# A change to a kernel

A Trainium2 kernel in Tile. Each change is traced through the code before it is run; then its result is given, and at the end why.

## The inputs

From the reference program:

~~~python
D_MODEL = 1024
BATCH = 1
SEQ = 512
DEPTH = 2
EPS = 1e-6
ROPE_THETA = 500000.0
Q_BLOCK = 128
D_FF = 2816
NEG_BIG = -1e30
FORCE_SCORE = 1e9
A_HEADS = 6
A_Q_RANK = 192
A_KV_RANK = 128
A_NOPE = 64
A_ROPE = 32
A_V = 64
B_HEADS = 6
B_KV_GROUPS = 2
B_HPG = B_HEADS // B_KV_GROUPS
B_DH = 64
B_ROT = B_DH // 4
CMP_LEN = 32
CMP_STRIDE = 16
SLC_LEN = 64
SLC_TOPN = 16
WINDOW = 512
C_HEADS = 4
C_DH = 32
C_ROT = C_DH // 4
MIX_WIDTH = A_HEADS * A_V + B_HEADS * B_DH + C_HEADS * 2 * C_DH
A_COLS = A_Q_RANK + A_KV_RANK + A_ROPE
B_COLS = B_HEADS * B_DH + 6 * B_KV_GROUPS * B_DH + 3 * B_HEADS
C_COLS = 3 * C_HEADS * 2 * C_DH
IN_COLS = A_COLS + B_COLS + C_COLS
kernel_name = 'hybrid_mla_nsa_diffattn_macaron'
~~~

The reference program's inputs, by name, type and shape:

~~~text
x: float32 [1, 512, 1024]
positions: int32 [1, 512]
ffn1_norm: float32 [2, 1024]
ffn1_wg: float32 [2, 1024, 2816]
ffn1_wu: float32 [2, 1024, 2816]
ffn1_wd: float32 [2, 2816, 1024]
mix_norm: float32 [2, 1024]
w_in: float32 [2, 1024, 2290]
mla_q_norm: float32 [2, 192]
mla_kv_norm: float32 [2, 128]
mla_w_uq: float32 [2, 192, 576]
mla_w_ukv: float32 [2, 128, 768]
nsa_pe_k: float32 [2, 32, 64]
nsa_pe_v: float32 [2, 32, 64]
nsa_phi_k1: float32 [2, 2048, 64]
nsa_phi_k2: float32 [2, 64, 64]
nsa_phi_v1: float32 [2, 2048, 64]
nsa_phi_v2: float32 [2, 64, 64]
diff_lq1: float32 [2, 32]
diff_lk1: float32 [2, 32]
diff_lq2: float32 [2, 32]
diff_lk2: float32 [2, 32]
diff_sub_norm: float32 [2, 64]
w_out: float32 [2, 1024, 1024]
ffn2_norm: float32 [2, 1024]
ffn2_wg: float32 [2, 1024, 2816]
ffn2_wu: float32 [2, 1024, 2816]
ffn2_wd: float32 [2, 2816, 1024]
final_norm: float32 [1024]
~~~

## The kernel

This version passes the check below. Lines that stand in the diff are not repeated here, as marked.

~~~python
import math
from contextlib import ExitStack
import concourse.bass as bass
import concourse.tile as tile
from concourse import mybir
from concourse._compat import with_exitstack
F32 = mybir.dt.float32
F32R = mybir.dt.float32r
BF16 = mybir.dt.bfloat16
I32 = mybir.dt.int32
AF = mybir.ActivationFunctionType
ALU = mybir.AluOpType
AX = mybir.AxisListType
P = 128
T = 512
NT = T // P
D = 1024
KD = D // P
DFF = 2816
# ... lines 20 to 25 stand in the diff
C_SCALE = 32.0 ** -0.5
INV_A = [float.fromhex(v) for v in (
    "0x1.0000000000000p+0", "0x1.c2ef780000000p-2", "0x1.8d27600000000p-3", "0x1.5dc95a0000000p-4",
    "0x1.3411900000000p-5", "0x1.0f53860000000p-6", "0x1.ddee9e0000000p-8", "0x1.a4ee400000000p-9",
    "0x1.72ba420000000p-10", "0x1.46831a0000000p-11", "0x1.1f91f00000000p-12", "0x1.fa8b860000000p-14",
    "0x1.be21880000000p-15", "0x1.88ec200000000p-16", "0x1.5a0f4e0000000p-17", "0x1.30c94e0000000p-18")]
INV_B = [float.fromhex(v) for v in (
    "0x1.0000000000000p+0", "0x1.8d27600000000p-3", "0x1.3411900000000p-5", "0x1.ddee9e0000000p-8",
    "0x1.72ba420000000p-10", "0x1.1f91f00000000p-12", "0x1.be21880000000p-15", "0x1.5a0f4e0000000p-17")]
INV_C = [float.fromhex(v) for v in (
    "0x1.0000000000000p+0", "0x1.3411900000000p-5", "0x1.72ba420000000p-10", "0x1.be21880000000p-15")]
T_POS = [(0, 0), (1, 0), (2, 0), (1, 384)]
C_ID, C_ONE, C_BLK, C_MSK, C_CM, C_C01, C_FRQ, C_SGN, C_END = 0, 128, 256, 384, 512, 640, 768, 771, 774
@with_exitstack
def tile_hybrid_trunk(ctx: ExitStack, tc: tile.TileContext, I, out, dbg=None):
# ... lines 41 to 47 stand in the diff
    sp = ctx.enter_context(tc.tile_pool(name="sp", bufs=1))
    pp = ctx.enter_context(tc.tile_pool(name="pp", bufs=1, space=bass.MemoryType.PSUM))
    dp = ctx.enter_context(tc.tile_pool(name="dp", bufs=1, space=bass.MemoryType.DRAM))
    uid = [0]
# ... lines 52 to 61 stand in the diff
        return sp.tile(list(shape), dt, tag=tag, name=nm(tag), bufs=bufs)
    def f32(ap):
        return ap.bitcast(F32) if ap.dtype == F32R else ap
    def split(src, hi, lo, scale=None):
        if scale is None:
            sc.copy(hi, src)
            ve.tensor_tensor(lo, src, f32(hi), op=ALU.subtract)
        else:
# ... lines 70 to 76 stand in the diff
        return hl
    def move(dst, src):
        sy.dma_start(f32(dst), f32(src))
    PASS = ((0, 0), (0, 1), (1, 0))
    def mm3(ps, pairs, first=True, last=True):
        n = len(pairs)
# ... lines 83 to 89 stand in the diff
        sc.activation(y, ms, AF.Ln)
        sc.activation(y, y, AF.Exp, scale=-0.5)
# ... lines 92 to 98 stand in the diff
    sy.dma_start(cst, I["consts"])
    ident = cst[:, C_ID:C_ID + P]
    ones = cst[:, C_ONE:C_ONE + P]
    blk = cst[:, C_BLK:C_BLK + P]
    cmask = cst[:, C_CM:C_CM + P].rearrange("p (i c) -> p i c", i=NT)
    c01 = cst[:, C_C01:C_C01 + P].rearrange("p (i c) -> p i c", i=NT)
    idb = cp.tile([P, P], BF16, name="idb")
    mskb = cp.tile([P, P], BF16, name="mskb")
    gp.tensor_copy(idb, ident)
# ... lines 108 to 143 stand in the diff
        for k in range(KD):
            t = btile()
            split(x[k], t[:, 0], t[:, 1], gains[:, gi, k:k + 1])
            hl.append(t)
            sq = tmp()
            sc.activation(sq, x[k], AF.Square)
            if acc is None:
                acc = sq
# ... lines 152 to 160 stand in the diff
        hs = []
        for f in range(KF):
# ... lines 163 to 169 stand in the diff
                pss.append(pj)
            if rs is None:
# ... lines 172 to 178 stand in the diff
            ht = btile()
# ... lines 180 to 186 stand in the diff
                mm3(py, [((lambda a, k=k, w=w: w[:, a, k * P:(k + 1) * P]),
                          (lambda b, k=k, c0=c0: hs[c0 + k][:, b])) for k in range(n)],
                    first=c0 == 0, last=c0 + n == KF)
            ve.scalar_tensor_tensor(x[m], py, 0.5, x[m], op0=ALU.mult, op1=ALU.add)
    SWAP16 = [(i + 16) % 32 for i in range(32)]
    SWAP8 = [i + 8 if i < 8 else i - 8 if i < 16 else i for i in range(32)]
    SWAP4 = [i + 4 if i < 4 else i - 4 if i < 8 else i for i in range(32)]
    def rope(dst, src, cos, sin, swap):
        sw = tmp()
        r0, r1 = dst[1]
        ve.stream_shuffle(sw[r0:r1], src, swap)
        ve.tensor_tensor(dst[0][r0:r1], src, cos[r0:r1], op=ALU.mult)
        gp.tensor_tensor(sw[r0:r1], sw[r0:r1], sin[r0:r1], op=ALU.mult)
        gp.tensor_tensor(dst[0][r0:r1], dst[0][r0:r1], sw[r0:r1], op=ALU.add)
    def tables(g, by=None):
        t = btile(F32)
        for j in range(2):
            sy.dma_start(t[:, j], tabs[g, j])
            if by is not None:
                gp.tensor_tensor(t[:, j], t[:, j], by, op=ALU.mult)
        return t[:, 0], t[:, 1]
    def to_natural(vt):
        ps = psum("s")
        for i in range(NT):
            pe.transpose(ps[:, i * P:(i + 1) * P], vt[:, i * P:(i + 1) * P], ident)
        v = btile(shape=(P, NT, 2, P))
        p4 = ps.rearrange("p (i h d) -> p i h d", i=NT, h=2)
        split(p4, v[:, :, :, 0:64], v[:, :, :, 64:128])
        return v
    def scores(passes):
        b, c = btile(F32), tmp()
        pn = [b[:, 0, 0:128], c[:, 0:256], b[:, 0, 128:512], b[:, 1]]
        sm = small([P, NT], "sm", bufs=4)
        for i in range(NT):
            n = (i + 1) * P
            ps = psum("s")
            for j, (q, k) in enumerate(passes):
                pe.matmul(ps[:, :n], q[:, i * P:n], k[:, :n], start=j == 0, stop=False)
            pe.matmul(ps[:, n - P:n], idb, mskb, start=False, stop=True)
            nmx = small([P, 1], "nmx", bufs=8)
            ve.reduce_max(nmx, ps[:, :n], axis=AX.X, negate=True)
# ... lines 228 to 234 stand in the diff
                bb, c = T_POS[j]
                if bb != b:
                    continue
                for i in range(j, NT):
                    o = c + (i - j) * P
                    pe.transpose(banks[b][:, o:o + P], pn[i][:, j * P:(j + 1) * P], ident)
            n = 2 * P if b == 2 else T
            split(banks[b][:, :n], pt[b][:, 0, :n], pt[b][:, 1, :n])
        return pt
    def weigh(po, pt, v, h, first, last):
        for j in reversed(range(NT)):
            b, c = T_POS[j]
            n = T - j * P
            f = first and j == NT - 1
            skip = first
            if f:
                pe.matmul(po[:, j * P:], v[:, j, h], pt[b][:, 0, c:c + n], start=True, stop=False, skip_group_check=skip)
            pe.matmul(po[:64, j * P:], v[:, j, h, 0:64], pt[b][:, 1, c:c + n], start=False, stop=False, skip_group_check=skip)
# ... lines 253 to 390 stand in the diff
            split(pt, ph[:, 0], ph[:, 1])
            xk = []
            xt = wp.tile([P, 2, WPAD], F32R, tag="whl", name=nm("whl"), bufs=3)
            for j in range(2):
                k = xt[:, j].rearrange("p (g n) -> p g n", g=2)
                for g in range(2):
                    move(k[0:64, g, 0:T], hl[64 * g:64 * g + 64, j])
                    move(k[0:64, g, T:], ph[:, j])
                    move(k[64:128, g, 0:T - 8], hl[64 * g:64 * g + 64, j, 8:])
                    move(k[64:128, g, T:T + 24], ph[:, j, 8:])
                xk.append(k.rearrange("p g (n b) -> p g n b", b=16))
            w = weights(phi[l])
            pj = psum("m")
            p3 = pj[:, :68].rearrange("p (g n) -> p g n", g=2)
            mm3(p3, [((lambda a, b=b: w[:, a, b * P:(b + 1) * P]), (lambda a, b=b: xk[a][:, :, :, b])) for b in range(8)])
            y1 = small([64, 2, 34], "y1", bufs=1)
            sc.copy(y1, p3[64:128])
            bias = small([64, 1], "cb")
            ve.tensor_tensor(bias, p3[0:64, 0, 32:33], y1[:, 0, 33:34], op=ALU.add)
            z = small([64, 2, 32], "cz", bufs=1)
            gp.memset(z, 0.0)
            ve.scalar_tensor_tensor(z[:, :, 0:31], p3[0:64, :, 0:31], bias, y1[:, :, 1:32], op0=ALU.add, op1=ALU.add)
            e = small([64, 2, 32], "ce", bufs=1)
            sc.activation(e, z, AF.Exp, scale=-1.0)
            ve.tensor_scalar(e, e, 1.0, None, op0=ALU.add)
            ve.reciprocal(e, e)
            ve.tensor_tensor(z, z, e, op=ALU.mult)
            zh = small([64, 2, 64], "czh", F32R)
            split(z.rearrange("p g c -> p (g c)"), zh[:, 0], zh[:, 1])
            return zh
        zk = compress(8, I["phi_k1"], I["pe_k"])
        zv = compress(9, I["phi_v1"], I["pe_v"])
        p2h = weights(I["phi2"][l], 64, 192)
        pj = psum("m")
        mm3(pj[:, :64], [((lambda a: p2h[:64, a, 0:128]), (lambda b: zk[:, b]))])
        kc = small([P, 2, 2, 32], "kc", F32R, bufs=1)
        split(pj[:, :64].rearrange("p (g c) -> p g c", g=2), kc[:, 0], kc[:, 1])
        pj = psum("m")
        for g in range(2):
            mm3(pj[:32, 64 * g:64 * g + 64], [((lambda a: zv[:, a, 32 * g:32 * g + 32]), (lambda b: p2h[:64, b, 128:192]))])
        vc = small([32, 2, P], "vc", F32R, bufs=1)
        split(pj[:32, :P].rearrange("p (g d) -> p g d", g=2), vc[:, :, 0:64], vc[:, :, 64:128])
        vca = small([P, 6, P], "vca", F32R, bufs=1)
        gp.memset(f32(vca), 0.0)
# ... lines 435 to 452 stand in the diff
            mx = small([P, 2, 6], "cmx")
            ve.reduce_max(mx, t4, axis=AX.X)
            ve.tensor_tensor(t4, t4, mx.unsqueeze(3).broadcast_to([P, 2, 6, 32]), op=ALU.subtract)
            sc.activation(t[:, :384], t[:, :384], AF.Exp)
            ve.reduce_sum(mx, t4, axis=AX.X)
            ve.reciprocal(mx, mx)
            gc = gate[:, i0:i0 + 2, 0:18].rearrange("p i (h b) -> p i h b", b=3)[:, :, :, 0]
            ve.tensor_tensor(mx, mx, gc, op=ALU.mult)
            gp.tensor_tensor(t4, t4, c01[:, i0:i0 + 2].unsqueeze(2).broadcast_to([P, 2, 6, 32]), op=ALU.mult)
            gp.tensor_tensor(t4, t4, mx.unsqueeze(3).broadcast_to([P, 2, 6, 32]), op=ALU.mult)
            for i in range(2):
                o = (i0 + i) * P
                pe.transpose(cb[0][:, o:o + P], t[:, i * 192:i * 192 + P], ident)
# ... lines 466 to 572 stand in the diff
        if dbg == "mix" and l == 0:
            break
        ffn(l, 3 * l + 2, I["ffn2_gu"], I["ffn2_d"])
    if dbg:
        for k in range(KD):
            sy.dma_start(out[:, k], x[k])
        return
    acc = None
    for k in range(KD):
        sq = tmp()
        sc.activation(sq, x[k], AF.Square)
        if acc is not None:
            gp.tensor_tensor(sq, sq, acc, op=ALU.add)
        acc = sq
    ps = psum("m")
    pe.matmul(ps, ones, acc, start=True, stop=True)
    rs = rsqrt(ps, 1.0 / D)
    for k in range(KD):
        o = tmp()
        ve.scalar_tensor_tensor(o, x[k], gains[:, 3 * L, k:k + 1], rs, op0=ALU.mult, op1=ALU.mult)
        sy.dma_start(out[:, k], o)
def _consts():
    import numpy as np
    c = np.zeros((P, C_END), np.float32)
    i = np.arange(P)
    c[:, C_ID:C_ID + P] = np.eye(P)
    c[:, C_ONE:C_ONE + P] = 1.0
    c[:, C_BLK:C_BLK + P] = (i[:, None] // 64 == i[None, :] // 64)
    c[:, C_MSK:C_MSK + P] = np.where(i[None, :] > i[:, None], -1e30, 0.0)
    for t in range(NT):
        q = t * P + i[:, None]
        j = np.arange(32)[None, :]
        ok = (16 * j + 31 <= q) & (j < 31)
        c[:, C_CM + 32 * t:C_CM + 32 * t + 32] = np.where(ok, 0.0, -1e30)
        c[:, C_C01 + 32 * t:C_C01 + 32 * t + 32] = ok
    for g, (inv, per) in enumerate(((INV_A, 32), (INV_B, 64), (INV_C, 32))):
        n = len(inv)
        for p in range(P):
            r = p % per
            if r < 2 * n:
                c[p, C_FRQ + g] = inv[r % n]
                c[p, C_SGN + g] = -1.0 if r < n else 1.0
    return c
def _lay(inputs):
    import numpy as np
    v = {k: np.asarray(a) for k, a in inputs.items()}
    o = {"consts": _consts()}
    o["xT"] = v["x"][0].T.reshape(KD, P, T).transpose(1, 0, 2)
    o["positions"] = v["positions"]
    g = [v[n][l] for l in range(L) for n in ("ffn1_norm", "mix_norm", "ffn2_norm")] + [v["final_norm"]]
    o["gains"] = np.stack(g).reshape(3 * L + 1, KD, P).transpose(2, 0, 1)
    for f in ("ffn1", "ffn2"):
        w = np.stack([v[f + "_wg"], v[f + "_wu"]], 1)
        o[f + "_gu"] = w.reshape(L, 2, KD, P, KF, P).transpose(0, 4, 1, 3, 2, 5).reshape(L, KF, 2, P, KD * P)
        o[f + "_d"] = v[f + "_wd"].reshape(L, KF, P, KD, P).transpose(0, 3, 2, 1, 4).reshape(L, KD, P, KF * P)
    B, C = 352, 352 + 1170
    cols = list(range(0, 128)) + list(range(128, 192)) + list(range(320, 352))
# ... lines 630 to 636 stand in the diff
    w = np.concatenate([wi[:, :, cols], wi[:, :, gates], pad, wi[:, :, rest]], 2)
    o["w_in"] = w.reshape(L, KD, P, 18, P).transpose(0, 3, 2, 1, 4).reshape(L, 18, P, KD * P)
    zero = np.zeros((L, 64), np.float32)
    o["mla_g"] = np.stack([v["mla_q_norm"][:, :P], np.concatenate([v["mla_q_norm"][:, P:], zero], 1), v["mla_kv_norm"]], 2)
    uq = v["mla_w_uq"].reshape(L, 192, 6, 96)
    o["w_uq"] = np.concatenate([uq[..., :64].reshape(L, 192, 384), uq[..., 64:].reshape(L, 192, 192)], 2)
    kvw = v["mla_w_ukv"].reshape(L, P, 6, 2, 64)
    o["w_ukv"] = kvw.transpose(0, 1, 3, 2, 4).reshape(L, P, 768)
    for n in "kv":
        ph = v[f"nsa_phi_{n}1"].reshape(L, 2, 2, 8, 64, 64)
        o[f"phi_{n}1"] = ph.transpose(0, 2, 4, 3, 1, 5).reshape(L, P, 8 * P)
        o[f"pe_{n}"] = v[f"nsa_pe_{n}"].transpose(0, 2, 1)
# ... lines 649 to 655 stand in the diff
def kernel(**inputs):
    import numpy as _np
    import concourse.bacc as _bacc
    import concourse.tile as _tile
    from concourse import mybir as _mybir
    from concourse.bass_utils import run_bass_kernel_spmd as _run
    nc = _bacc.Bacc("TRN2", target_bir_lowering=False, num_devices=1)
    arrays, args = {}, {}
    for name, a in _lay(inputs).items():
        arrays[f"in_{name}_dram"] = a
        args[name] = nc.dram_tensor(f"in_{name}_dram", a.shape, _mybir.dt.from_np(a.dtype), kind="ExternalInput").ap()
    out = nc.dram_tensor("out_0_dram", (P, KD, T), F32, kind="ExternalOutput").ap()
    with _tile.TileContext(nc) as tc:
        tile_hybrid_trunk(tc, args, out)
    r = _run(nc, [arrays], core_ids=[0])
    got = r.results[0]["out_0_dram"]
    return _np.ascontiguousarray(got.transpose(1, 0, 2).reshape(D, T).T[None])
~~~

## The check

Each version is built for the chip and then run in the instruction-level simulator with its race detector on. The run must end, and the outputs must be finite and agree with the reference within bounds. A version can fail by a data race, a semaphore race, a deadlock, NaN or inf, wrong values, a read of memory that it has not written, or a refusal by the build. The simulator fills memory that was never written with NaN and refuses most reads of bytes that still belong to an earlier tile. Tile gives a tile its slot at its first write; tiles of one tag take their slots in the order in which the code first writes them, while other ready work may be reordered; a deadlock over slots is found when the kernel is built.

## Change 1, to the kernel above

~~~diff
--- before.py
+++ after.py
@@ -20,6 +20,7 @@
 KF = DFF // P
 L = 2
 EPS = 1e-6
+NB = 35
 WPAD = 2 * (T + 32)
 A_SCALE = 96.0 ** -0.5
 B_SCALE = 64.0 ** -0.5
@@ -41,7 +42,6 @@
     nc = tc.nc
     pe, ve, sc, gp, sy = nc.tensor, nc.vector, nc.scalar, nc.gpsimd, nc.sync
     cp = ctx.enter_context(tc.tile_pool(name="cp", bufs=1))
-    xp = ctx.enter_context(tc.tile_pool(name="xp", bufs=1))
     wp = ctx.enter_context(tc.tile_pool(name="wp", bufs=1))
     bp = ctx.enter_context(tc.tile_pool(name="bp", bufs=1))
     tp = ctx.enter_context(tc.tile_pool(name="tp", bufs=1))
@@ -52,10 +52,15 @@
     def nm(s):
         uid[0] += 1
         return f"{s}_{uid[0]}"
-    def psum(tag, shape=(P, T)):
-        return pp.tile(list(shape), F32, tag=tag, name=nm("ps" + tag), bufs={"m": 3, "s": 3, "o": 2}[tag])
+    BANKS = {"m": 2, "s": 3, "t": 2, "o": 1}
+    ALL = "mstmstso"
+    turn = [0]
+    def psum(tags, shape=(P, T)):
+        turn[0] += 1
+        tag = tags[turn[0] % len(tags)]
+        return pp.tile(list(shape), F32, tag=tag, name=nm("ps" + tag), bufs=BANKS[tag])
     def btile(dt=F32R, shape=(P, 2, T)):
-        return bp.tile(list(shape), dt, tag="b", name=nm("b"), bufs=30)
+        return bp.tile(list(shape), dt, tag="b", name=nm("b"), bufs=NB)
     def tmp(dt=F32, shape=(P, T)):
         return tp.tile(list(shape), dt, tag="t", name=nm("t"), bufs=7)
     def small(shape, tag, dt=F32, bufs=2):
@@ -70,7 +75,7 @@
             sc.mul(hi, src, scale)
             ve.scalar_tensor_tensor(lo, src, scale, f32(hi), op0=ALU.mult, op1=ALU.subtract)
     def weights(src, rows=P, cols=8 * P):
-        raw = wp.tile([P, 8 * P], F32, tag="raw", name=nm("raw"), bufs=3)
+        raw = wp.tile([P, 8 * P], F32, tag="raw", name=nm("raw"), bufs=2)
         sy.dma_start(raw[:rows, :cols], src)
         hl = wp.tile([P, 2, WPAD], F32R, tag="whl", name=nm("whl"), bufs=3)
         split(raw[:rows, :cols], hl[:rows, 0, :cols], hl[:rows, 1, :cols])
@@ -83,7 +88,7 @@
         for k, (w, x) in enumerate(pairs):
             for j, (a, b) in enumerate(PASS):
                 pe.matmul(ps, w(a), x(b), start=first and k == 0 and j == 0, stop=last and k == n - 1 and j == 2)
-    def rsqrt(ps, mul, out_scale=None, extra=None):
+    def rsqrt(ps, mul, r=None):
         ms = tmp()
         ve.tensor_scalar(ms, ps, mul, EPS, op0=ALU.mult, op1=ALU.add)
         y = tmp()
@@ -92,7 +97,7 @@
         a = tmp()
         ve.scalar_tensor_tensor(a, y, -0.5, y, op0=ALU.mult, op1=ALU.mult)
         ve.tensor_tensor(a, a, ms, op=ALU.mult)
-        r = small([P, T], "rstd", bufs=3)
+        r = small([P, T], "rstd", bufs=3) if r is None else r
         ve.scalar_tensor_tensor(r, a, 1.5, y, op0=ALU.add, op1=ALU.mult)
         return r
     cst = cp.tile([P, C_END], F32, name="cst")
@@ -108,36 +113,41 @@
     gp.tensor_copy(mskb, cst[:, C_MSK:C_MSK + P])
     gains = cp.tile([P, 3 * L + 1, KD], F32, name="gains")
     sy.dma_start(gains, I["gains"])
-    x = []
-    for k in range(KD):
-        t = xp.tile([P, T], F32, name=f"x{k}")
-        sy.dma_start(t, I["xT"][:, k])
-        x.append(t)
-    pos_i = tmp(I32)
-    sy.dma_start(pos_i, I["positions"].broadcast_to([P, T]))
-    pos = tmp()
-    ve.tensor_copy(pos, pos_i)
+    x = [None] * KD
+    xs = dp.tile([P, KD, T], F32, name="xs")
+    def load_x(src):
+        for k in range(0, KD, 2):
+            t = btile(F32)
+            for j in range(2):
+                sy.dma_start(t[:, j], src[:, k + j])
+                x[k + j] = t[:, j]
+    load_x(I["xT"])
     tabs = dp.tile([3, 2, P, T], F32, name="tabs")
-    for g in range(3):
-        ang, n, r = tmp(), tmp(), tmp()
-        ve.tensor_scalar(ang, pos, cst[:, C_FRQ + g:C_FRQ + g + 1], None, op0=ALU.mult)
-        ve.tensor_scalar(n, ang, 1.0 / (2 * math.pi), 12582912.0, op0=ALU.mult, op1=ALU.add)
-        ve.tensor_scalar(n, n, -12582912.0, None, op0=ALU.add)
-        c1 = 6.28125
-        c2 = float.fromhex("0x1.fb4p-10")
-        c3 = 2 * math.pi - c1 - c2
-        ve.scalar_tensor_tensor(r, n, -c1, ang, op0=ALU.mult, op1=ALU.add)
-        ve.scalar_tensor_tensor(r, n, -c2, r, op0=ALU.mult, op1=ALU.add)
-        ve.scalar_tensor_tensor(r, n, -c3, r, op0=ALU.mult, op1=ALU.add)
-        ve.tensor_scalar(r, r, 3.1415925, -3.1415925, op0=ALU.min, op1=ALU.max)
-        s, h = tmp(), tmp()
-        sc.activation(s, r, AF.Sin)
-        sc.activation(h, r, AF.Sin, scale=0.5)
-        ve.tensor_scalar(s, s, cst[:, C_SGN + g:C_SGN + g + 1], None, op0=ALU.mult)
-        ve.tensor_tensor(h, h, h, op=ALU.mult)
-        ve.tensor_scalar(h, h, -2.0, 1.0, op0=ALU.mult, op1=ALU.add)
-        sy.dma_start(tabs[g, 0], h)
-        sy.dma_start(tabs[g, 1], s)
+    def rotary():
+        pos_i = tmp(I32)
+        sy.dma_start(pos_i, I["positions"].broadcast_to([P, T]))
+        pos = tmp()
+        ve.tensor_copy(pos, pos_i)
+        for g in range(3):
+            ang, n, r = tmp(), tmp(), tmp()
+            ve.tensor_scalar(ang, pos, cst[:, C_FRQ + g:C_FRQ + g + 1], None, op0=ALU.mult)
+            ve.tensor_scalar(n, ang, 1.0 / (2 * math.pi), 12582912.0, op0=ALU.mult, op1=ALU.add)
+            ve.tensor_scalar(n, n, -12582912.0, None, op0=ALU.add)
+            c1 = 6.28125
+            c2 = float.fromhex("0x1.fb4p-10")
+            c3 = 2 * math.pi - c1 - c2
+            ve.scalar_tensor_tensor(r, n, -c1, ang, op0=ALU.mult, op1=ALU.add)
+            ve.scalar_tensor_tensor(r, n, -c2, r, op0=ALU.mult, op1=ALU.add)
+            ve.scalar_tensor_tensor(r, n, -c3, r, op0=ALU.mult, op1=ALU.add)
+            ve.tensor_scalar(r, r, 3.1415925, -3.1415925, op0=ALU.min, op1=ALU.max)
+            s, h = tmp(), tmp()
+            sc.activation(s, r, AF.Sin)
+            sc.activation(h, r, AF.Sin, scale=0.5)
+            ve.tensor_scalar(s, s, cst[:, C_SGN + g:C_SGN + g + 1], None, op0=ALU.mult)
+            ve.tensor_tensor(h, h, h, op=ALU.mult)
+            ve.tensor_scalar(h, h, -2.0, 1.0, op0=ALU.mult, op1=ALU.add)
+            sy.dma_start(tabs[g, 0], h)
+            sy.dma_start(tabs[g, 1], s)
     def norm_in(gi):
         hl = []
         acc = None
@@ -152,9 +162,10 @@
             else:
                 gp.tensor_tensor(sq, sq, acc, op=ALU.add)
                 acc = sq
-        ps = psum("m")
+        ps = psum("o")
         pe.matmul(ps, ones, acc, start=True, stop=True)
         return hl, ps
+    last_silu = [None]
     def ffn(l, gi, wgu, wd):
         xg, ps = norm_in(gi)
         rs = None
@@ -163,7 +174,7 @@
             w2 = [weights(wgu[l, f, j]) for j in range(2)]
             pss = []
             for j in range(2):
-                pj = psum("m")
+                pj = psum(ALL)
                 wj = w2[j]
                 mm3(pj, [((lambda a, k=k, wj=wj: wj[:, a, k * P:(k + 1) * P]),
                           (lambda b, k=k: xg[k][:, b])) for k in range(KD)])
@@ -172,7 +183,7 @@
                 rs = rsqrt(ps, 1.0 / D)
             g = tmp()
             ve.tensor_tensor(g, pss[0], rs, op=ALU.mult)
-            sc.activation(g, g, AF.Silu)
+            last_silu[0] = sc.activation(g, g, AF.Silu)
             u = tmp()
             ve.tensor_tensor(u, pss[1], rs, op=ALU.mult)
             gp.tensor_tensor(u, u, g, op=ALU.mult)
@@ -180,7 +191,7 @@
             split(u, ht[:, 0], ht[:, 1])
             hs.append(ht)
         for m in range(KD):
-            py = psum("m")
+            py = psum(ALL)
             for c0 in range(0, KF, 8):
                 n = min(8, KF - c0)
                 w = weights(wd[l, m, :, c0 * P:(c0 + n) * P], cols=n * P)
@@ -228,7 +239,7 @@
             sc.activation(pn[i], ps[:, :n], AF.Exp, bias=nmx, accum_out=sm[:, i:i + 1])
         return pn, sm
     def turned(pn):
-        banks = [psum("s") for _ in range(3)]
+        banks = [psum("t") for _ in range(3)]
         pt = [btile(), btile(), tmp(F32R, (P, 2, 2 * P))]
         for b in range(3):
             for j in range(NT):
@@ -253,138 +264,136 @@
             if not f:
                 pe.matmul(po[:, j * P:], v[:, j, h], pt[b][:, 0, c:c + n], start=False, stop=last and j == 0, skip_group_check=skip)
     def fold(po, dst, s):
-        t = tmp()
-        sc.copy(t[64 * s:64 * s + 64], po[64:128])
-        ve.tensor_tensor(dst[64 * s:64 * s + 64], po[0:64], t[64 * s:64 * s + 64], op=ALU.add)
+        d = dst[64 * s:64 * s + 64]
+        sc.copy(d, po[64:128])
+        ve.tensor_tensor(d, po[0:64], d, op=ALU.add)
+    def scale_rows(pn, f):
+        for i in range(NT):
+            if i < 2:
+                gp.tensor_scalar(pn[i], pn[i], f[:, i:i + 1], None, op0=ALU.mult)
+            else:
+                ve.tensor_scalar(pn[i], pn[i], f[:, i:i + 1], None, op0=ALU.mult)
     def mix(l):
         xg, ps = norm_in(3 * l + 1)
+        for k in range(KD):
+            sy.dma_start(xs[:, k], x[k])
         win = I["w_in"]
         rs = [None]
+        with tc.issue_after(last_silu[0].ins):
+            table_set = sc.preload_act_table_set("natural_log_exp_and_others")
         def project(c):
             w = weights(win[l, c])
             pj = psum("m")
             mm3(pj, [((lambda a, k=k: w[:, a, k * P:(k + 1) * P]), (lambda b, k=k: xg[k][:, b])) for k in range(KD)])
             if rs[0] is None:
-                rs[0] = rsqrt(ps, 1.0 / D)
+                with tc.issue_after(table_set.ins):
+                    rs[0] = rsqrt(ps, 1.0 / D)
             return pj
-        ot = []
+        def scaled(pj, by):
+            t = tmp()
+            ve.tensor_tensor(t, pj, by, op=ALU.mult)
+            return t
+        def halves(t, scale=None, n=P):
+            hl = btile()
+            split(t[:n], hl[:n, 0], hl[:n, 1], scale if scale is None or isinstance(scale, float) else scale[:n])
+            return hl
         mg = small([P, 3], "mg")
         sy.dma_start(mg, I["mla_g"][l])
-        ca = []
-        for c in range(3):
-            pj = project(c)
-            t = tmp()
-            ve.tensor_tensor(t, pj, rs[0], op=ALU.mult)
-            ca.append(t)
-        n1 = 64
-        sq = [tmp() for _ in range(3)]
-        ca_hl = []
-        for c, n in ((0, P), (1, n1), (2, P)):
-            sc.activation(sq[c][:n], ca[c][:n], AF.Square)
-            t = btile()
-            split(ca[c][:n], t[:n, 0], t[:n, 1], mg[:n, c:c + 1])
-            ca_hl.append(t)
-        pq = psum("m")
+        ca_hl, sq = [], []
+        for c, n in ((0, P), (1, 64), (2, P)):
+            t = scaled(project(c), rs[0])
+            q = tmp()
+            sc.activation(q[:n], t[:n], AF.Square)
+            sq.append(q)
+            ca_hl.append(halves(t, mg[:, c:c + 1], n))
+            if c == 1:
+                gps = psum("o")
+                for i in range(NT):
+                    pe.transpose(gps[:, i * 32:(i + 1) * 32], t[96:128, i * P:(i + 1) * P], ident[96:128, 96:128])
+                gate = small([P, NT, 32], "gate", bufs=1)
+                gf = gate.rearrange("p i c -> p (i c)")
+                sc.activation(gf, gps[:, :P], AF.Exp, scale=-1.0)
+                ve.tensor_scalar(gf, gf, 1.0, None, op0=ALU.add)
+                ve.reciprocal(gf, gf)
+                cosa, sina = tables(0)
+                kpe = tmp()
+                rope((kpe, (64, 96)), t[64:96], cosa, sina, SWAP16)
+                kp = btile()
+                split(kpe[64:96], kp[64:96, 0], kp[64:96, 1])
+        pq = psum("o")
         pe.matmul(pq, ones, sq[0], start=True, stop=False)
-        pe.matmul(pq, ones[:n1], sq[1][:n1], start=False, stop=True)
-        pk = psum("m")
-        pe.matmul(pk, ones, sq[2], start=True, stop=True)
+        pe.matmul(pq, ones[:64], sq[1][:64], start=False, stop=True)
         rq = rsqrt(pq, 1.0 / 192)
         ve.tensor_scalar(rq, rq, A_SCALE, None, op0=ALU.mult)
+        pk = psum("o")
+        pe.matmul(pk, ones, sq[2], start=True, stop=True)
         rk = rsqrt(pk, 1.0 / P)
-        gps = psum("m")
-        for i in range(NT):
-            pe.transpose(gps[:, i * 32:(i + 1) * 32], ca[1][96:128, i * P:(i + 1) * P], ident[96:128, 96:128])
-        gate = small([P, NT, 32], "gate", bufs=1)
-        gf = gate.rearrange("p i c -> p (i c)")
-        sc.activation(gf, gps[:, :P], AF.Exp, scale=-1.0)
-        ve.tensor_scalar(gf, gf, 1.0, None, op0=ALU.add)
-        ve.reciprocal(gf, gf)
-        cosa, sina = tables(0)
-        kpe = tmp()
-        rope((kpe, (64, 96)), ca[1][64:96], cosa, sina, SWAP16)
-        kp = btile()
-        split(kpe[64:96], kp[64:96, 0], kp[64:96, 1])
-        gp.tensor_tensor(cosa, cosa, rq, op=ALU.mult)
-        gp.tensor_tensor(sina, sina, rq, op=ALU.mult)
-        wq0 = weights(I["w_uq"][l, :P], P, 576)
-        wq1 = weights(I["w_uq"][l, P:], 64, 576)
-        wkv = weights(I["w_ukv"][l], P, 768)
-        def up_q(pj, c0, n):
-            mm3(pj, [((lambda a: wq0[:, a, c0:c0 + n]), (lambda b: ca_hl[0][:, b])),
-                     ((lambda a: wq1[:64, a, c0:c0 + n]), (lambda b: ca_hl[1][:64, b]))])
-        qr = []
-        for c0, n in ((384, P), (512, 64)):
-            pj = psum("m")
-            up_q(pj[:n], c0, n)
+        cosc, sinc = tables(2, rs[0])
+        dl = small([P, 4, 32], "dl", bufs=1)
+        sy.dma_start(dl, I["diff_l"][l:l + 1].broadcast_to([P, 4, 32]))
+        dn = small([P, 1], "dn")
+        sy.dma_start(dn, I["sub_norm"][l])
+        lam0 = 0.8 - 0.6 * math.exp(-0.3 * l)
+        ve.tensor_tensor(dl[:, 0:2], dl[:, 0:2], dl[:, 2:4], op=ALU.mult)
+        le = small([P, 2], "le")
+        ve.reduce_sum(le, dl[:, 0:2], axis=AX.X)
+        sc.activation(le, le, AF.Exp)
+        nlam = small([P, 1], "nlam")
+        ve.tensor_tensor(nlam, le[:, 1:2], le[:, 0:1], op=ALU.subtract)
+        ve.tensor_scalar(nlam, nlam, -lam0, None, op0=ALU.add)
+        ve.tensor_scalar(dn, dn, 1.0 - lam0, None, op0=ALU.mult)
+        cq, ck, cv = [], [], []
+        for c in range(12, 16):
             t = tmp()
-            rope((t, (0, n)), pj[:n], cosa, sina, SWAP16)
-            hl = btile()
-            split(t[:n], hl[:n, 0], hl[:n, 1])
-            qr.append(hl)
-        for a in range(3):
-            pj = psum("m")
-            up_q(pj, a * P, P)
-            t = tmp()
-            ve.tensor_tensor(t, pj, rq, op=ALU.mult)
-            qn = btile()
-            split(t, qn[:, 0], qn[:, 1])
-            pj = psum("m")
-            mm3(pj, [((lambda c: wkv[:, c, a * P:(a + 1) * P]), (lambda b: ca_hl[2][:, b]))])
-            t = tmp()
-            ve.tensor_tensor(t, pj, rk, op=ALU.mult)
-            kn = btile()
-            split(t, kn[:, 0], kn[:, 1])
-            pj = psum("m")
-            mm3(pj, [((lambda c: wkv[:, c, 384 + a * P:384 + (a + 1) * P]), (lambda b: ca_hl[2][:, b]))])
-            t = tmp()
-            ve.tensor_tensor(t, pj, rk, op=ALU.mult)
-            v = to_natural(t)
+            rope((t, (0, P)), project(c), cosc, sinc, SWAP4)
+            (cq if c < 14 else ck).append(halves(t, C_SCALE if c < 14 else None))
+        for a in range(2):
+            cv.append(to_natural(scaled(project(16 + a), rs[0])))
+        ot = []
+        for a in range(2):
             of = tmp()
             for s in range(2):
-                h = 2 * a + s
-                q, k = btile(), btile()
-                r = qr[h // 4]
-                move(q[0:64], qn[64 * s:64 * s + 64])
-                move(q[64:96], r[32 * (h % 4):32 * (h % 4) + 32])
-                move(k[0:64], kn[64 * s:64 * s + 64])
-                move(k[64:96], kp[64:96])
-                pn, sm = scores([(q[:96, b], k[:96, c]) for c, b in PASS])
-                ve.reciprocal(sm, sm)
-                for i in range(NT):
-                    gp.tensor_scalar(pn[i], pn[i], sm[:, i:i + 1], None, op0=ALU.mult)
-                pt = turned(pn)
+                pns = []
+                for m in range(2):
+                    r = 32 * (2 * s + m)
+                    b = btile()
+                    for j, (kj, qj) in enumerate(PASS):
+                        move(b[32 * j:32 * j + 32, 0], cq[a][r:r + 32, qj])
+                        move(b[32 * j:32 * j + 32, 1], ck[a][r:r + 32, kj])
+                    pn, sm = scores([(b[:96, 0], b[:96, 1])])
+                    ve.reciprocal(sm, sm)
+                    pns.append((pn, sm))
+                (p1, s1), (p2, s2) = pns
+                ve.tensor_scalar(s2, s2, nlam, None, op0=ALU.mult)
+                for j in range(NT):
+                    sc.mul(p2[j], p2[j], s2[:, j:j + 1])
+                    ve.scalar_tensor_tensor(p1[j], p1[j], s1[:, j:j + 1], p2[j], op0=ALU.mult, op1=ALU.add)
+                pt = turned(p1)
                 po = psum("o")
-                weigh(po, pt, v, s, True, True)
+                weigh(po, pt, cv[a], s, True, True)
                 fold(po, of, s)
-            o = btile()
-            split(of, o[:, 0], o[:, 1])
-            ot.append(o)
+            q = tmp()
+            sc.activation(q, of, AF.Square)
+            pj = psum("m")
+            pe.matmul(pj, blk, q, start=True, stop=True)
+            r = rsqrt(pj, 1.0 / 64, tmp())
+            ve.tensor_tensor(of, of, r, op=ALU.mult)
+            ot.append(halves(of, dn))
         cosb, sinb = tables(1, rs[0])
         def project_b(c):
-            pj = project(c)
             t = tmp()
-            rope((t, (0, P)), pj, cosb, sinb, SWAP8)
+            rope((t, (0, P)), project(c), cosb, sinb, SWAP8)
             return t
         qs = []
         for i in range(3):
-            t = project_b(3 + i)
-            hl = btile()
-            split(t, hl[:, 0], hl[:, 1], B_SCALE)
+            hl = halves(project_b(3 + i), B_SCALE)
             q = btile()
-            for g in range(2):
+            for s in range(2):
                 for j in range(2):
-                    move(q[64 * j:64 * j + 64, g], hl[64 * g:64 * g + 64, j])
-            qs.append(q)
+                    move(q[64 * j:64 * j + 64, s], hl[64 * s:64 * s + 64, j])
+                qs.append(q[:, s])
         def compress(c, phi, pe_t):
-            if c == 8:
-                t = project_b(c)
-            else:
-                pj = project(c)
-                t = tmp()
-                ve.tensor_tensor(t, pj, rs[0], op=ALU.mult)
-            hl = btile()
-            split(t, hl[:, 0], hl[:, 1])
+            hl = halves(project_b(c) if c == 8 else scaled(project(c), rs[0]))
             pt = small([64, 32], "pe", bufs=1)
             sy.dma_start(pt, pe_t[l])
             ph = small([64, 2, 32], "peh", F32R, bufs=1)
@@ -435,18 +444,28 @@
         for h in range(6):
             r = 32 * (h % 4)
             move(vca[r:r + 32, h], vc[:, h // 3])
+        kk, vv = [], []
+        for c in range(2):
+            hl = halves(project_b(6 + c))
+            kg = []
+            for g in range(2):
+                k = btile()
+                for s in range(2):
+                    move(k[64 * s:64 * s + 64], hl[64 * g:64 * g + 64])
+                kg.append(k)
+            kk.append(kg)
+        for c in range(2):
+            vv.append(to_natural(scaled(project(10 + c), rs[0])))
         pca = [btile(), btile()]
-        cb = [psum("o"), psum("o")]
+        cb = [psum("t"), psum("t")]
         for i0 in (0, 2):
             pj = psum("m")
             p4 = pj[:, :384].rearrange("p (i h c) -> p i h c", i=2, h=6)
             for i in range(2):
                 for h in range(6):
-                    g = h // 3
-                    ii = i0 + i
-                    q = qs[h % 3][:, g, ii * P:(ii + 1) * P]
-                    pe.matmul(p4[:, i, h], q, kc[:, 0, g], start=True, stop=False)
-                    pe.matmul(p4[:, i, h], q, kc[:, 1, g], start=False, stop=True)
+                    q = qs[h][:, (i0 + i) * P:(i0 + i + 1) * P]
+                    pe.matmul(p4[:, i, h], q, kc[:, 0, h // 3], start=True, stop=False)
+                    pe.matmul(p4[:, i, h], q, kc[:, 1, h // 3], start=False, stop=True)
             t = tmp()
             t4 = t[:, :384].rearrange("p (i h c) -> p i h c", i=2, h=6)
             ve.tensor_tensor(t4, p4, cmask[:, i0:i0 + 2].unsqueeze(2).broadcast_to([P, 2, 6, 32]), op=ALU.add)
@@ -466,107 +485,80 @@
                 pe.transpose(cb[1][:64, o:o + P], t[:, i * 192 + P:i * 192 + 192], ident)
         split(cb[0], pca[0][:, 0], pca[0][:, 1])
         split(cb[1][:64], pca[1][:64, 0], pca[1][:64, 1])
-        kk, vv = [], []
-        for c in range(2):
-            t = project_b(6 + c)
-            hl = btile()
-            split(t, hl[:, 0], hl[:, 1])
-            kg = []
-            for g in range(2):
-                k = btile()
-                for s in range(2):
-                    move(k[64 * s:64 * s + 64], hl[64 * g:64 * g + 64])
-                kg.append(k)
-            kk.append(kg)
-            pj = project(10 + c)
+        cosa, sina = tables(0, rq)
+        wq0 = weights(I["w_uq"][l, :P], P, 576)
+        wq1 = weights(I["w_uq"][l, P:], 64, 576)
+        def up_q(pj, c0, n):
+            mm3(pj, [((lambda a: wq0[:, a, c0:c0 + n]), (lambda b: ca_hl[0][:, b])),
+                     ((lambda a: wq1[:64, a, c0:c0 + n]), (lambda b: ca_hl[1][:64, b]))])
+        qr, qn = [], []
+        for c0, n in ((384, P), (512, 64)):
+            pj = psum("m")
+            up_q(pj[:n], c0, n)
             t = tmp()
-            ve.tensor_tensor(t, pj, rs[0], op=ALU.mult)
-            vv.append(to_natural(t))
-        for i in range(3):
-            of = tmp()
-            for g in range(2):
-                h = 3 * g + i
-                po = psum("o")
-                n = P if h < 4 else 64
-                pa = pca[h // 4]
-                pe.matmul(po, vca[:n, h], pa[:n, 0], start=True, stop=False)
-                pe.matmul(po[:64], vca[:n, h, 0:64], pa[:n, 1], start=False, stop=False)
-                for c in range(2):
-                    pn, sm = scores([(qs[i][:, g], kk[c][g][:, j]) for j in range(2)])
-                    ve.reciprocal(sm, sm)
-                    ve.tensor_tensor(sm, sm, gate[:, :, 3 * h + 1 + c], op=ALU.mult)
-                    for j in range(NT):
-                        gp.tensor_scalar(pn[j], pn[j], sm[:, j:j + 1], None, op0=ALU.mult)
-                    pt = turned(pn)
-                    weigh(po, pt, vv[c], g, False, c == 1)
-                fold(po, of, g)
-            o = btile()
-            split(of, o[:, 0], o[:, 1])
-            ot.append(o)
-        cosc, sinc = tables(2, rs[0])
-        dl = small([P, 4, 32], "dl", bufs=1)
-        sy.dma_start(dl, I["diff_l"][l:l + 1].broadcast_to([P, 4, 32]))
-        dn = small([P, 1], "dn")
-        sy.dma_start(dn, I["sub_norm"][l])
-        lam0 = 0.8 - 0.6 * math.exp(-0.3 * l)
-        ve.tensor_tensor(dl[:, 0:2], dl[:, 0:2], dl[:, 2:4], op=ALU.mult)
-        le = small([P, 2], "le")
-        ve.reduce_sum(le, dl[:, 0:2], axis=AX.X)
-        sc.activation(le, le, AF.Exp)
-        nlam = small([P, 1], "nlam")
-        ve.tensor_tensor(nlam, le[:, 1:2], le[:, 0:1], op=ALU.subtract)
-        ve.tensor_scalar(nlam, nlam, -lam0, None, op0=ALU.add)
-        ve.tensor_scalar(dn, dn, 1.0 - lam0, None, op0=ALU.mult)
-        for a in range(2):
-            hl = []
-            for c in range(2):
-                pj = project(12 + 2 * c + a)
-                t = tmp()
-                rope((t, (0, P)), pj, cosc, sinc, SWAP4)
-                b = btile()
-                split(t, b[:, 0], b[:, 1], C_SCALE if c == 0 else None)
-                hl.append(b)
-            pj = project(16 + a)
-            t = tmp()
-            ve.tensor_tensor(t, pj, rs[0], op=ALU.mult)
-            v = to_natural(t)
+            rope((t, (0, n)), pj[:n], cosa, sina, SWAP16)
+            qr.append(halves(t, None, n))
+        for a in range(3):
+            pj = psum("m")
+            up_q(pj, a * P, P)
+            qn.append(halves(scaled(pj, rq)))
+        wkv = weights(I["w_ukv"][l], P, 768)
+        for a in range(3):
+            pj = psum("m")
+            mm3(pj, [((lambda c: wkv[:, c, a * P:(a + 1) * P]), (lambda b: ca_hl[2][:, b]))])
+            kn = halves(scaled(pj, rk))
+            pj = psum("m")
+            mm3(pj, [((lambda c: wkv[:, c, 384 + a * P:384 + (a + 1) * P]), (lambda b: ca_hl[2][:, b]))])
+            v = to_natural(scaled(pj, rk))
             of = tmp()
             for s in range(2):
-                pns = []
-                for m in range(2):
-                    r = 32 * (2 * s + m)
-                    b = btile()
-                    for j, (kj, qj) in enumerate(PASS):
-                        move(b[32 * j:32 * j + 32, 0], hl[0][r:r + 32, qj])
-                        move(b[32 * j:32 * j + 32, 1], hl[1][r:r + 32, kj])
-                    pn, sm = scores([(b[:96, 0], b[:96, 1])])
-                    ve.reciprocal(sm, sm)
-                    pns.append((pn, sm))
-                (p1, s1), (p2n, s2) = pns
-                ve.tensor_scalar(s2, s2, nlam, None, op0=ALU.mult)
-                for j in range(NT):
-                    gp.tensor_scalar(p2n[j], p2n[j], s2[:, j:j + 1], None, op0=ALU.mult)
-                    ve.scalar_tensor_tensor(p1[j], p1[j], s1[:, j:j + 1], p2n[j], op0=ALU.mult, op1=ALU.add)
-                pt = turned(p1)
+                h = 2 * a + s
+                q, k = btile(), btile()
+                r = qr[h // 4]
+                move(q[0:64], qn[a][64 * s:64 * s + 64])
+                move(q[64:96], r[32 * (h % 4):32 * (h % 4) + 32])
+                move(k[0:64], kn[64 * s:64 * s + 64])
+                move(k[64:96], kp[64:96])
+                pn, sm = scores([(q[:96, b], k[:96, c]) for c, b in PASS])
+                ve.reciprocal(sm, sm)
+                scale_rows(pn, sm)
+                pt = turned(pn)
                 po = psum("o")
                 weigh(po, pt, v, s, True, True)
                 fold(po, of, s)
-            sq2 = tmp()
-            sc.activation(sq2, of, AF.Square)
-            pj = psum("m")
-            pe.matmul(pj, blk, sq2, start=True, stop=True)
-            r = rsqrt(pj, 1.0 / 64)
-            ve.tensor_tensor(of, of, r, op=ALU.mult)
-            o = btile()
-            split(of, o[:, 0], o[:, 1], dn)
-            ot.append(o)
-        for m in range(KD):
-            w = weights(I["w_out"][l, m])
-            py = psum("m")
-            mm3(py, [((lambda a, k=k: w[:, a, k * P:(k + 1) * P]), (lambda b, k=k: ot[k][:, b])) for k in range(KD)])
-            ve.tensor_tensor(x[m], py, x[m], op=ALU.add)
+            ot.append(halves(of))
+        for i in range(3):
+            of = tmp()
+            for s in range(2):
+                h = 2 * i + s
+                g = h // 3
+                po = None
+                for c in range(2):
+                    pn, sm = scores([(qs[h], kk[c][g][:, j]) for j in range(2)])
+                    ve.reciprocal(sm, sm)
+                    ve.tensor_tensor(sm, sm, gate[:, :, 3 * h + 1 + c], op=ALU.mult)
+                    scale_rows(pn, sm)
+                    pt = turned(pn)
+                    if po is None:
+                        po = psum("o")
+                        n = P if h < 4 else 64
+                        pa = pca[h // 4]
+                        pe.matmul(po, vca[:n, h], pa[:n, 0], start=True, stop=False)
+                        pe.matmul(po[:64], vca[:n, h, 0:64], pa[:n, 1], start=False, stop=False)
+                    weigh(po, pt, vv[c], g, False, c == 1)
+                fold(po, of, s)
+            ot.append(halves(of))
+        load_x(xs)
+        for c0, n in ((0, 2), (2, 3), (5, 3)):
+            for m in range(KD):
+                w = weights(I["w_out"][l, m, :, c0 * P:(c0 + n) * P], cols=n * P)
+                py = psum("m")
+                mm3(py, [((lambda a, k=k: w[:, a, k * P:(k + 1) * P]), (lambda b, k=k: ot[c0 + k][:, b])) for k in range(n)])
+                ve.tensor_tensor(x[m], py, x[m], op=ALU.add)
     for l in range(L):
         ffn(l, 3 * l, I["ffn1_gu"], I["ffn1_d"])
+        if l == 0:
+            rotary()
         if dbg == "ffn1" and l == 0:
             break
         mix(l)
@@ -630,7 +622,7 @@
     gates = list(range(B + 1152, B + 1170))
     wi = v["w_in"]
     pad = np.zeros((L, D, 14), np.float32)
-    bq = [B + 64 * h + d for i in range(3) for h in (i, i + 3) for d in range(64)]
+    bq = list(range(B, B + 384))
     kv = B + 384
     part = {n: list(range(kv + 128 * j, kv + 128 * j + 128)) for j, n in enumerate(("kc", "vc", "ks", "vs", "kw", "vw"))}
     rest = list(range(192, 320)) + bq + part["ks"] + part["kw"] + part["kc"] + part["vc"] + part["vs"] + part["vw"] + list(range(C, C + 768))
@@ -649,7 +641,7 @@
     o["phi2"] = np.concatenate([v["nsa_phi_k2"], v["nsa_phi_k2"], v["nsa_phi_v2"]], 2)
     o["diff_l"] = np.stack([v["diff_lq1"], v["diff_lq2"], v["diff_lk1"], v["diff_lk2"]], 1)
     o["sub_norm"] = np.concatenate([v["diff_sub_norm"], v["diff_sub_norm"]], 1)[:, :, None]
-    rows = list(range(384)) + [384 + 64 * h + d for i in range(3) for h in (i, i + 3) for d in range(64)] + list(range(768, 1024))
+    rows = list(range(768, 1024)) + list(range(768))
     wo = v["w_out"][:, rows]
     o["w_out"] = wo.reshape(L, KD, P, KD, P).transpose(0, 3, 2, 1, 4).reshape(L, KD, P, KD * P)
     return {k: np.ascontiguousarray(a) for k, a in o.items()}
~~~

### Trace

1. The hunks in diff order.
 - `NB = 35` is new, and pool `xp` (eight `[P, T]` tiles) goes.
 - `psum` gets `BANKS` m2/s3/t2/o1 and a rotating `ALL`; tag `b` goes 30→35.
 - `raw` goes 3→2.
 - `rsqrt` takes an optional `r`.
 - `x` lives in tag `b` through `load_x`; DRAM tile `xs` is new; `rotary()` is deferred.
 - `norm_in` uses `psum("o")`; `ffn` uses `psum(ALL)` and records `last_silu`.
 - `turned` uses tag `t`; `fold` works in place; `scale_rows` is new.
 - `mix` is reordered to C, B projections, compression, A attention, B attention. It has a table preload, an `x` spill and reload, and a split `w_out`.
 - Host: `bq` is in natural order, and the `w_out` rows are permuted.

2. Space. Tag `b` grows 5 × 4096 = 20480 bytes per partition. `xp` returns 8 × 2048 = 16384 and `raw` returns 4096, together 20480. The growth is zero. PSUM is 2+3+2+1 = 8 banks, all that the Trainium skill gives a partition.

3. Tag `b` in `ffn`. Live are `x` 4, `xg` 8 and `hs` up to KF = 22, so 34 of 35. The previous phase's `ot` (8 tiles) is last read by the `w_out` matmuls, which need none of the new tiles, so those slots come back.

4. Tag `b` in `mix`.
 - At entry `x` 4 and `xg` 8 are live. `x` dies after `sy.dma_start(xs[:, k], x[k])`.
 - `ca_hl` 3 and `kp` 1 bring it to 12. `tables(2)`, `cq`/`ck` 4 and `cv` 2 make 19, then 18 once the table dies.
 - C attention adds two score tiles, two `pt` tiles and up to two `ot`, about 24.
 - Then `xg` 8, `ca_hl` 3, `kp` 1, `ot` 2, the table, `qs` 3, `kk` 4, `vv` 2 and one `hl` make 25.
 - After project(11) `xg` dies. With `pca` 2 the count is 17; `tables(0, rq)`, `qr` 2 and `qn` 3 raise it to 23.
 - The A loop adds `kn`, `v`, `q`, `k`, one score tile, two `pt` and three `ot`, near 30.
 - At `load_x(xs)`, `ot` 8 and `x` 4 remain. No point reaches 35.

5. Tag `t` of `tp` has 7 slots. In the `ca` loop at c=1: q0, t, q1, kpe, sw = 5. At `rsqrt(pq)`: three squares plus ms, y, a = 6. The C `rsqrt(pj, 1.0 / 64, tmp())`: of, q, ms, y, a, r = 6 at most. C attention: of, two `c` tiles and pt[2] = 4. `rotary` holds pos plus ang, n, r, s, h = 6. `rstd` has 3 slots for rs, rq and rk; the C statistic no longer uses it. All fit.

6. Does `turned` deadlock with three `t` tiles on two slots? A slot is taken at first write. Bank 0 is transposed into and read by `split(banks[b]...)` within b=0. banks[2] is first written in trip b=2, after that split in the code, and the split needs nothing of bank 2. In compression `cb` takes both `t` slots, uses only `m` between, and frees them by its two splits before the next `turned`. This closes.

7. Tag `o` has one slot. In `mix`: norm `ps` is read by `rsqrt` in project(0). Then `gps` is read by Exp, `pq` by its rsqrt, and `pk` is allocated after that rsqrt. Each `po` is freed by `fold`. In the B loop `po` is created at c=0 after `turned` and kept through c=1, which uses only `s` and `t`.

8. Can `psum(ALL)` hand out `o` in the first pair of an `ffn`, while norm `ps` is unread?
 - Turn values: first ffn `ps` is 1, so the pair has 2 and 3: `t`, `m`. An ffn uses 1+44+8 = 53 turns.
 - A mix uses 260: 1+3+1+2+4+4 = 15 up to `cv`; C 2×25 = 50; `qs` 3; compression 4, kc/vc 2, kk/vv 6, cb and pj 4; `qr`/`qn` 5; A 3×19 = 57; B 3×30 = 90; `w_out` 24.
 - The next ffn `ps` values are 314, 367 and 680. The pairs mod 8 are (3,4), (0,1) and (1,2); none is 7.
 - Even a collision would leave `ve.tensor_scalar(ms, ps, ...)` dependent on `ps` alone. Later trips that draw `o` find `ps` read. Neighbouring letters in `ALL` differ, the wrap o→m included, so no pair wants one tag twice.

9. `m` with two slots: every `pj` is consumed before the next-but-one is created. `whl` with three: `xt` and `w` in compress; `wq0` and `wq1` live to the last `qn`, then `wkv` is the third. `raw` with two dies at each split.

10. Who writes `tabs` before `tables(0)`? `rotary()` runs after `ffn(0, ...)` and before `mix(0)`; no `ffn` reads `tabs`. `xs` is written for all eight k at each mix and read by `load_x(xs)`; it is a DRAM tile, so store-to-load and layer 1's store after layer 0's load are tracked. The Trainium skill's DMA page requires a wait on the first DMA's completion, since a shared queue does not order them; the tile dependency supplies that wait. `x` is unchanged between, because `w_out` adds only after the reload.

11. Does `scaled(project(c), rs[0])` read None on c=0? Python evaluates `project(c)` first, which fills `rs[0]`, then indexes it. `tables(2, rs[0])` comes later. `kpe` uses the unscaled table on the already scaled `t`; `tables(0, rq)` reloads a fresh copy for the queries, matching the old in-place multiplication.

12. Head order. `bq` is B..B+383, so chunk 3+i holds heads 2i and 2i+1. `move(q[64*j...], s)` stacks hi and lo of head 2i+s, and `qs.append(q[:, s])` makes qs[h] head h. Compression uses `qs[h]` with `kc[:, ., h // 3]`. `gate` is indexed 3h+b. `pca[h // 4]` with `vca` rows 32*(h%4) covers h=0, 3 and 5 (64 rows for h≥4). The B loop takes `g = h // 3` for keys and values and folds at s. The key tiles repeat hi/hi and lo/lo on both halves, so two passes cover the product.

13. Output rows. `ot` is C 2, A 3, B 3. `rows` is 768..1023, then 0..767: the same order. The groups (0,2), (2,3), (5,3) slice the weight at `c0 * P` and use `ot[c0 + k]`; each group is complete in its own `py`, then added to `x[m]`. C chunks 12,13 are q (scaled), 14,15 k, 16,17 v, agreeing with the old `12 + 2 * c + a`.

14. Operands. `fold`: `sc.copy(d, po[64:128])`, then VectorE reads one PSUM and one SBUF input. The Trainium skill allows one PSUM tensor input, and the in-place output has the same extent. The read of `d` follows the copy by a tracked dependency. `scale_rows` gives GpSimd only SBUF tiles. `halves` slices an AP scale and passes floats unchanged. For n=64 only the first 64 rows are read later: `ca_hl[1][:64]`, and `qr[1]` rows 0..63 for h=4,5.

15. The preload. It follows the last Silu, and the Ln/Exp of the first `rsqrt` follow it; all are ScalarE edges pointing forward in the code, so no cycle. Could layer 0's Sin land after it? That costs a table switch: the Trainium skill says the back end puts a load before every activation that needs one. That `.ins` and `preload_act_table_set` exist is not shown by the printed lines; nothing contradicts them.

16. Weighing. Slots, banks, bytes, head permutations and DRAM order all close. The riskiest access is the third `t` bank in `turned` with two slots, closed by the split inside each trip of `b`; next is the single `o` bank, closed by each reader preceding the next allocation. The remaining doubt is the builder's treatment of the preload call. The forecast is a pass.

Verdict before the run: it passes the check (chance of passing: 85 in 100).

### Result

The version passed the check.

## Why change 1 passed

A near version deadlocked:

~~~text
DeadlockException: Deadlock detected!
Tile cz_586_3700 (needed by I-3701, InstMemset from kernel.py::420) is waiting for a slot of tag 'cz' of pool 'sp' (bufs=1); all of that tag's slots are held by cz_570_3598.
Tile vca_1945_11676 (needed by I-11677, InstMemset from kernel.py::443) is waiting for a slot of tag 'vca' of pool 'sp' (bufs=1); all of that tag's slots are held by vca_595_3733.
Tile pe_1912_11485 (needed by I-11486, InstDMACopy from kernel.py::398) is waiting for a slot of tag 'pe' of pool 'sp' (bufs=1); all of that tag's slots are held by pe_578_3644.
[cut]
~~~

From that version to this one:

~~~diff
--- before.py
+++ after.py
@@ -89,5 +89,5 @@
             for j, (a, b) in enumerate(PASS):
                 pe.matmul(ps, w(a), x(b), start=first and k == 0 and j == 0, stop=last and k == n - 1 and j == 2)
-    def rsqrt(ps, mul, out_scale=None, extra=None):
+    def rsqrt(ps, mul, r=None):
         ms = tmp()
         ve.tensor_scalar(ms, ps, mul, EPS, op0=ALU.mult, op1=ALU.add)
@@ -98,5 +98,5 @@
         ve.scalar_tensor_tensor(a, y, -0.5, y, op0=ALU.mult, op1=ALU.mult)
         ve.tensor_tensor(a, a, ms, op=ALU.mult)
-        r = small([P, T], "rstd", bufs=3)
+        r = small([P, T], "rstd", bufs=3) if r is None else r
         ve.scalar_tensor_tensor(r, a, 1.5, y, op0=ALU.add, op1=ALU.mult)
         return r
@@ -377,5 +377,5 @@
             pj = psum("m")
             pe.matmul(pj, blk, q, start=True, stop=True)
-            r = rsqrt(pj, 1.0 / 64)
+            r = rsqrt(pj, 1.0 / 64, tmp())
             ve.tensor_tensor(of, of, r, op=ALU.mult)
             ot.append(halves(of, dn))
~~~

The place that could most easily break is the head statistic after the first pair of C heads. Tag `rstd` has `bufs=3`, and `rs[0]`, `rq` and `rk` already hold all three slots. All three are read later: `tables(1, rs[0])`, `tables(0, rq)`, `scaled(pj, rk)`. The line `r = rsqrt(pj, 1.0 / 64, tmp())` takes the result from tag `t` (7 slots, at most 6 live here).

In the near version `r = rsqrt(pj, 1.0 / 64)` asks for a fourth `rstd` tile. It waits for a slot, and `halves(of, dn)` waits for it. That `btile()` comes before the one in `tables(1, rs[0])`, and tiles of one tag are first written in code order, so the reads that would free a slot cannot be reached.

The printed part of the message names only `cz`, `vca` and `pe`, tags of the later compression; it is cut before any `rstd` line. That these are followers of the `rstd` wait is likely. The differing lines are only `rsqrt`'s optional `r` and this call. The kernel before the change ran its C heads last, when `rq` and `rk` had no more readers, so three slots sufficed there. The slot rule comes from the check's description.

On a chip. No chip run of this version is shown, and a pass in the simulator leaves that open.

The trace in hindsight. The forecast was right. Step 5 decided it: "`rstd` has 3 slots for rs, rq and rk; the C statistic no longer uses it", and it counts the six `t` tiles. It does not say that all three stay live past the C heads, and step 16 ranks the `t` and `o` banks as riskiest instead. The recount gives 53 turns for an ffn, 260 for a mix, and zero net growth in step 2. Step 15 rested on unprinted builder behaviour for `preload_act_table_set` and `.ins`; the pass settles that the build accepts them.

To carry over. When a block is moved earlier in a kernel with slot-limited tags, recount for each tag it allocates from how many older tiles are still read after the block's new place, small statistic tags included.
